# A change to a kernel

A Trainium2 kernel in Tile. Each change is traced through the code before it is run; then its result is given, and at the end why.

## The inputs

From the reference program:

~~~python
D_MODEL = 1024
BATCH = 1
SEQ = 2048
DEPTH = 1
N_MEM = 256
RMS_EPS = 1e-6
RG_HEADS = 8
RG_HEAD_DIM = 64
RG_W = RG_HEADS * RG_HEAD_DIM
CONV_WIDTH = 4
LRU_C = 8.0
DA_HEADS = 4
DA_HEAD_DIM = 64
DA_V_DIM = 2 * DA_HEAD_DIM
DA_W = DA_HEADS * DA_V_DIM
LAYER_INDEX = 1
LAMBDA_INIT = 0.8 - 0.6 * math.exp(-0.3 * (LAYER_INDEX - 1))
Q_BLOCK = 128
XA_HEADS = 4
XA_HEAD_DIM = 128
XA_W = XA_HEADS * XA_HEAD_DIM
D_MIX = RG_W + DA_W + XA_W
IN_SPLITS = [RG_W, RG_W,
             DA_HEADS * 2 * DA_HEAD_DIM, DA_HEADS * 2 * DA_HEAD_DIM,
             DA_W, DA_W,
             XA_W, XA_W]
D_IN = sum(IN_SPLITS)
kernel_name = "hymba_style_rglru_diffattn_memxattn_layer"
_first_inputs = setup_inputs
_narrow_inputs = setup_inputs
~~~

The reference program's inputs, by name, type and shape:

~~~text
x: float32 [1, 2048, 1024]
mem: float32 [1, 256, 1024]
g_pre: float32 [1024]
g_mem: float32 [1024]
w_in: float32 [1024, 4096]
w_mem_kv: float32 [1024, 1024]
conv_w: float32 [4, 512]
conv_b: float32 [512]
w_rg_a: float32 [8, 64, 64]
b_rg_a: float32 [512]
w_rg_x: float32 [8, 64, 64]
b_rg_x: float32 [512]
lru_lambda: float32 [512]
lambda_q1: float32 [64]
lambda_k1: float32 [64]
lambda_q2: float32 [64]
lambda_k2: float32 [64]
g_subln: float32 [128]
w_out: float32 [1536, 1024]
g_post: float32 [1024]
~~~

## The kernel

This version passes the check below. Parts that the changes do not touch are left out, as marked.

~~~python
import math
from contextlib import ExitStack
import concourse.bass as bass
import concourse.tile as tile
from concourse import mybir
from concourse._compat import with_exitstack
from concourse.masks import make_identity
F32 = mybir.dt.float32
F32R = mybir.dt.float32r
AF = mybir.ActivationFunctionType
ALU = mybir.AluOpType
AX = mybir.AxisListType
D = 1024
SEQ = 2048
KB = D // 128
CH = 512
NCH = SEQ // CH
NT = SEQ // 128
NMEM = 256
EPS = 1e-6
LAMBDA_INIT = 0.8 - 0.6 * math.exp(-0.3 * 0.0)
# ... lines 22 to 27 stand in the diff
    + [("qk", h, (8 + h, 12 + h)) for h in (2, 3)]
    + [("v", 1, (18, 19)), ("g", 0, (20, 21)), ("g", 1, (22, 23))]
    + [("xa", h, (28 + h, 24 + h)) for h in range(4)]
    + [("rg", b, (b, 4 + b)) for b in range(4)]
)
MEM_PAIRS = [(0, 1), (2, 3), (4, 5), (6, 7)]
V_GPRE, V_GMEM, V_CW, V_CB, V_BA, V_BX, V_LRU, V_SUB, V_N = 0, 8, 16, 32, 36, 40, 44, 48, 49
@with_exitstack
def hybrid_layer(
    ctx: ExitStack,
# ... lines 38 to 40 left out
    w_in: bass.AP,
    w_mem: bass.AP,
    w_out: bass.AP,
# ... lines 44 to 46 left out
    g_post: bass.AP,
    out: bass.AP,
):
    nc = tc.nc
    PS = bass.MemoryType.PSUM
    const = ctx.enter_context(tc.tile_pool(name="const", bufs=1))
    tiny = ctx.enter_context(tc.tile_pool(name="tiny", bufs=3))
# ... lines 54 to 63 stand in the diff
    psT = ctx.enter_context(tc.tile_pool(name="psT", bufs=2, space=PS))
    dr = ctx.enter_context(tc.tile_pool(name="dr", bufs=1, space=bass.MemoryType.DRAM))
    def f4(name, shape=(128, 1024), dt=F32, pool=p4):
        return pool.tile(list(shape), dt, tag="f4", name=name)
    def f2(name, shape=(128, 516), dt=F32):
        return p2.tile(list(shape), dt, tag="f2", name=name)
    def bigt(name, shape, dt=F32R):
        return big.tile(list(shape), dt, tag="big", name=name)
    def ps_m(name, shape=(128, 512)):
        return psM.tile(list(shape), F32, tag="M", name=name)
    def ps_s(name, shape=(128, 512)):
        return psS.tile(list(shape), F32, tag="S", name=name)
    def ps_o(name, shape=(128, 512)):
        return psO.tile(list(shape), F32, tag="O", name=name)
    def ps_t(name, shape=(128, 512)):
        return psT.tile(list(shape), F32, tag="T", name=name)
    def asf(ap):
        return ap.bitcast(F32)
    QD = [[[dr.tile([2, 128, CH], F32, name=f"QD{h}{w}{c}") for c in range(NCH)] for w in range(2)]
          for h in range(4)]
    VD = [[dr.tile([128, 2, 4, 128], F32, name=f"VD{h}{c}") for c in range(NCH)] for h in range(4)]
    GD = [[dr.tile([128, CH], F32, name=f"GD{h}{c}") for c in range(NCH)] for h in range(4)]
    YD = [[dr.tile([4, 128, 4, 128], F32, name=f"YD{g}{c}") for c in range(NCH)] for g in range(3)]
    ident = const.tile([128, 128], F32, name="ident")
    ones_r = const.tile([128, 128], F32R, name="ones_r")
    cmask = const.tile([128, 128], F32, name="cmask")
    vec = const.tile([128, V_N], F32, name="vec")
    lam_in = f2("lam_in", (128, 4, 64))
    lam_s = f2("lam_s", (128, 2, 64))
    sp = const.tile([128, 6, 4], F32, name="sp")
    nlam = const.tile([128, 1], F32, name="nlam")
# ... lines 95 to 113 left out
        nc.vector.tensor_scalar(ones_r, ident, 0.0, 1.0, op0=ALU.mult, op1=ALU.add)
    def setup2():
# ... lines 116 to 124 left out
        neg, ab, z, s1, s2, acc = (sp[:, i, :] for i in range(6))
        nc.vector.tensor_scalar_mul(neg, L, -1.0)
        nc.vector.tensor_max(ab, L, neg)
        nc.scalar.activation(z, ab, AF.Exp, scale=-1.0)
        nc.vector.tensor_scalar_add(s1, z, 2.0)
        nc.vector.reciprocal(s1, s1)
# ... lines 131 to 137 left out
        nc.vector.tensor_scalar_max(neg, neg, 0.0)
        nc.vector.tensor_add(acc, acc, neg)
        nc.vector.tensor_scalar_mul(nsp8, acc, -8.0)
# ... lines 141 to 177 stand in the diff
        nc.gpsimd.tensor_scalar(v, ss, 1.0 / n, EPS, op0=ALU.mult, op1=ALU.add)
        nc.scalar.activation(r, v, AF.Ln)
        nc.scalar.activation(r, r, AF.Exp, scale=-0.5)
        nc.gpsimd.tensor_mul(t, r, r)
        nc.gpsimd.tensor_mul(t, t, v)
        nc.gpsimd.tensor_scalar(t, t, -0.5, 1.5, op0=ALU.mult, op1=ALU.add)
        nc.gpsimd.tensor_mul(r, r, t)
    def sigmoid(o, z, nb=0.0):
        nc.scalar.activation(o, z, AF.Exp, scale=-1.0, bias=nb)
        nc.scalar.activation(o, o, AF.Ln, bias=1.0)
        nc.scalar.activation(o, o, AF.Exp, scale=-1.0)
    def norm_rows(tiles):
        n = len(tiles)
        ss = tiny.tile([128, n], F32, tag="ss", name="ss")
# ... lines 192 to 222 stand in the diff
            t = f4(name, pool=pe)
            nc.sync.dma_start(t, src[i * 128:(i + 1) * 128, :])
            ts.append(t)
        return ts
# ... lines 227 to 264 stand in the diff
                        memT[0][:, kb, :], memT[1][:, kb, :], kb == 0, kb == KB - 1)
                else:
# ... lines 267 to 272 stand in the diff
                cs = slice((p - 2) * 256, (p - 2) * 256 + 256)
# ... lines 274 to 285 stand in the diff
        if which == 0:
            nc.scalar.activation(t[:, 0], o, AF.Copy, scale=DA_SCALE)
            nc.vector.scalar_tensor_tensor(t[:, 1], o, DA_SCALE, asf(t[:, 0]), op0=ALU.mult, op1=ALU.subtract)
        else:
            nc.scalar.copy(t[:, 0], o)
            nc.vector.tensor_sub(t[:, 1], o, asf(t[:, 0]))
        nc.sync.dma_start(QD[h][which][c].rearrange("l p t -> p l t"), asf(t))
    def ev_v(hp, c, half, o):
        t = f4("vhl", (128, 2, 2, 2, 128), F32R)
        ov = o.rearrange("p (t h d) -> p h t d", t=2, h=2)
        for hh in range(2):
            nc.scalar.copy(t[:, 0, hh], ov[:, hh])
            nc.vector.tensor_sub(t[:, 1, hh], ov[:, hh], asf(t[:, 0, hh]))
        for hh in range(2):
            nc.sync.dma_start(VD[2 * hp + hh][c][:, :, 2 * half:2 * half + 2, :], asf(t[:, :, hh]))
    def ev_g(hp, c, half, o):
        t = f2("gs", (128, CH))
        sigmoid(t, o)
        nc.vector.tensor_mul(t, o, t)
        nc.sync.dma_start(GD[2 * hp + half][c], t)
    def store_y(g, k, c, y):
        nc.sync.dma_start(YD[g][c][:, :, k, :].rearrange("t p k -> p t k"),
                          y.rearrange("p (t k) -> p t k", k=128))
    def ev_xa(h, c, which, o):
        if which == 0:
            sg = f2("xag", (128, CH))
            sigmoid(sg, o)
            nc.vector.tensor_mul(sg, o, sg)
            state["xag"] = sg
            return
        sg = state.pop("xag")
# ... lines 317 to 324 stand in the diff
        for j in range(2):
            s = ps_s("xas", (128, 2, 256))
            for b in range(2):
                i = 2 * j + b
                ts = slice(i * 128, i * 128 + 128)
                mm3(s[:, b, :], q[:, 0, ts], q[:, 1, ts], kmh[:, h, :], kml[:, h, :], True, True)
            js = slice(2 * j, 2 * j + 2)
            nc.vector.tensor_reduce(out=nm[:, js], in_=s, op=ALU.max, axis=AX.X)
            nc.vector.tensor_scalar_mul(nm[:, js], nm[:, js], -XA_SCALE)
            for b in range(2):
                i = 2 * j + b
                nc.scalar.activation(P[:, i, :], s[:, b, :], AF.Exp, scale=XA_SCALE,
                                     bias=nm[:, i:i + 1], accum_out=l[:, i:i + 1])
# ... lines 338 to 361 stand in the diff
        raw = f4("rgraw", (128, 1024))
        nc.sync.dma_start(raw, w_rg)
        state["rgh"] = f4("rgh", (128, 4, 2, 128), F32R)
        state["rgl"] = f4("rgl", (128, 4, 2, 128), F32R)
        split_weight(raw, state["rgh"].rearrange("p a b c -> p (a b c)"),
                     state["rgl"].rearrange("p a b c -> p (a b c)"))
    def ev_rg(b, c, which, o):
        if which == 0:
            xr = f2("xr")
            if c == 0:
                nc.gpsimd.memset(xr[:, 0:3], 0.0)
            else:
                nc.gpsimd.tensor_copy(xr[:, 0:3], halo[:, b, :])
            nc.scalar.copy(xr[:, 3:515], o)
            if c < NCH - 1:
                nc.gpsimd.tensor_copy(halo[:, b, :], xr[:, 512:515])
            xc = f2("xc")
            cw = V_CW + 4 * b
            nc.vector.tensor_scalar(xc[:, 0:CH], xr[:, 0:CH], vec[:, cw:cw + 1], vec[:, V_CB + b:V_CB + b + 1],
                                    op0=ALU.mult, op1=ALU.add)
            for k in range(1, 4):
                nc.vector.scalar_tensor_tensor(xc[:, 0:CH], xr[:, k:k + CH], vec[:, cw + k:cw + k + 1],
                                               xc[:, 0:CH], op0=ALU.mult, op1=ALU.add)
            xh = f4("xchl", (128, 2, CH), F32R)
            nc.vector.tensor_copy(xh[:, 0], xc[:, 0:CH])
            nc.gpsimd.tensor_sub(xh[:, 1], xc[:, 0:CH], asf(xh[:, 0]))
            state["xc"] = xc, xh
            return
        xc, xh = state.pop("xc")
# ... lines 391 to 397 stand in the diff
            o = ps_s("rgo")
            mm3(o, state["rgh"][:, b, g, :], state["rgl"][:, b, g, :], xh[:, 0], xh[:, 1], True, True)
            sigmoid(ri[:, g, :], o, nbias[:, 4 * g + b:4 * g + b + 1])
        r, i = ri[:, 0, :], ri[:, 1, :]
        a = f2("rga", (128, CH))
        nc.scalar.activation(a, r, AF.Exp, scale=nsp8[:, b:b + 1])
        nc.scalar.activation(r, r, AF.Exp, scale=nsp16[:, b:b + 1])
        nc.gpsimd.tensor_mul(i, i, xc[:, 0:CH])
        nc.vector.tensor_scalar(r, r, 1.0, 1.0, op0=ALU.min, op1=ALU.subtract)
        nc.scalar.activation(r, r, AF.Ln, scale=-1.0, bias=tinyb)
        nc.scalar.activation(r, r, AF.Exp, scale=0.5)
        nc.gpsimd.tensor_mul(i, i, r)
        nc.vector.tensor_tensor_scan(r, a, i, 0.0 if c == 0 else carry[:, b:b + 1], op0=ALU.mult, op1=ALU.add)
        if c < NCH - 1:
# ... lines 412 to 417 stand in the diff
            if small:
                ks.append(f4("k2", (128, 2, CH), F32R, pw if i < 3 else p4))
                vs.append(f4("v2", (128, 2, 4, 128), F32R, pw if i < 3 else p4))
            else:
                if i % 2 == 0:
                    t = bigt("kv", (128, 4, 1024))
                ks.append(t[:, i % 2, :].rearrange("p (c t) -> p c t", c=2))
                vs.append(t[:, 2 + i % 2, :].rearrange("p (l t e) -> p l t e", l=2, t=4))
        for i in range(n):
            for l in range(2):
                nc.sync.dma_start(asf(ks[i][l * 64:(l + 1) * 64]),
                                  QD[h][1][i][l].rearrange("(c r) t -> r c t", c=2))
            nc.sync.dma_start(asf(vs[i]), VD[h][i])
        return ks, vs
    def load_q2(h, qb):
        t = f2("q2", (128, 2, 2, 128), F32R)
        cs = slice((qb % 4) * 128, (qb % 4) * 128 + 128)
        for ab in range(2):
            for l in range(2):
                rows = slice(64 * (l ^ ab), 64 * (l ^ ab) + 64)
# ... lines 438 to 606 stand in the diff
                            ot = o[:, t * 256:(t + 1) * 256]
                            steps.append((t, kb, ot, hh[:, kb, tk], hl[:, kb, tk], w[:, 0, kb % 2, :],
                                          w[:, 1, kb % 2, :]))
                    else:
# ... lines 611 to 670 stand in the diff
        g = f4("yg", (128, 2, 4, 128), F32R)
        hi, lo = g[:, 0].rearrange("p a b -> p (a b)"), g[:, 1].rearrange("p a b -> p (a b)")
        nc.scalar.copy(hi, raw)
# ... lines 674 to 694 stand in the diff
                junk = f2("junk", (128, 512))
                nc.scalar.activation(junk, o, AF.Square, accum_out=ss[:, half:half + 1])
            r = tiny.tile([128, 1], F32, tag="r3", name="r3")
            xt = f4("xres")
# ... lines 699 to 713 stand in the diff
    import concourse.tile as _tile
    from concourse import mybir as _mybir
    from concourse.bass_utils import run_bass_kernel_spmd as _run
    a = {k: _np.asarray(v) for k, v in inputs.items()}
    def pieces(w, pairs):
        w = w.reshape(4, 2, 128, -1, 128)
        return _np.stack([
            w[:, :, :, list(p), :].transpose(0, 2, 1, 3, 4).reshape(4, 128, 512) for p in pairs
        ]).reshape(-1, 128, 512)
    def cols(v, n):
        return v.reshape(n, 128).T
    w_rg = _np.zeros((128, 4, 2, 128), _np.float32)
    for g, w in enumerate((a["w_rg_a"], a["w_rg_x"])):
# ... lines 727 to 736 left out
    feeds = [
# ... lines 738 to 745 left out
        ("g_post", a["g_post"]),
    ]
    nc = _bacc.Bacc("TRN2", target_bir_lowering=False, num_devices=1)
    arrays, args = {}, []
    for name, v in feeds:
        v = _np.ascontiguousarray(v)
        arrays[f"in_{name}_dram"] = v
        args.append(nc.dram_tensor(f"in_{name}_dram", v.shape, _mybir.dt.from_np(v.dtype),
                                   kind="ExternalInput").ap())
# ... lines 755 to 760 stand in the diff
~~~

## The check

Each version is built for the chip and then run in the instruction-level simulator with its race detector on. The run must end, and the outputs must be finite and agree with the reference within bounds. A version can fail by a data race, a semaphore race, a deadlock, NaN or inf, wrong values, a read of memory that it has not written, or a refusal by the build. The simulator fills memory that was never written with NaN and refuses most reads of bytes that still belong to an earlier tile. Tile gives a tile its slot at its first write; tiles of one tag take their slots in the order in which the code first writes them, while other ready work may be reordered; a deadlock over slots is found when the kernel is built. The race detector takes semaphore waits and drains, with what follows from them, as order. Queue order serves between TensorE's matmuls and transposes, except in the row-tile case below; on another engine it does not order a compute instruction's write after an earlier compute instruction's read, whatever the distance. It also counts as data races, when nothing orders them, two engines on one PSUM bank and 32-partition quadrant, reads included; two matmuls from different row tiles of one tiling mode into one bank and quadrant; and two Pool instructions in which different Q7 cores both read or both write the same 16 partitions, the cores being counted from each operand's start partition. A wait on an engine's compute instruction covers its earlier compute instructions. Most reads of SBUF or PSUM bytes last written under another tensor's name are refused, padding included.

## Change 1, to the kernel above

~~~diff
--- before.py
+++ after.py
@@ -22,6 +22,7 @@
 XA_SCALE = 128.0 ** -0.5
 DA_SCALE = 0.125
 NEG = -1e30
+S_GAP, T_GAP = 1.6, 1.7
 PAIRS = (
     [("qk", h, (8 + h, 12 + h)) for h in (0, 1)]
     + [("v", 0, (16, 17))]
@@ -54,10 +55,10 @@
     big = ctx.enter_context(tc.tile_pool(name="big", bufs=6))
     pe = ctx.enter_context(tc.tile_pool(name="pe", bufs=6))
     pw = ctx.enter_context(tc.tile_pool(name="pw", bufs=6))
-    p4 = ctx.enter_context(tc.tile_pool(name="p4", bufs=8))
+    p4 = ctx.enter_context(tc.tile_pool(name="p4", bufs=7))
     pt_p = ctx.enter_context(tc.tile_pool(name="pt", bufs=2))
     praw = ctx.enter_context(tc.tile_pool(name="praw", bufs=3))
-    p2 = ctx.enter_context(tc.tile_pool(name="p2", bufs=7))
+    p2 = ctx.enter_context(tc.tile_pool(name="p2", bufs=9))
     psM = ctx.enter_context(tc.tile_pool(name="psM", bufs=2, space=PS))
     psS = ctx.enter_context(tc.tile_pool(name="psS", bufs=3, space=PS))
     psO = ctx.enter_context(tc.tile_pool(name="psO", bufs=1, space=PS))
@@ -141,37 +142,40 @@
         nc.vector.tensor_scalar_mul(nsp16, acc, -16.0)
         nc.vector.tensor_scalar_mul(nbias, vec[:, V_BA:V_BA + 8], -1.0)
         nc.vector.tensor_scalar_mul(gsub, vec[:, V_SUB:V_SUB + 1], 1.0 - LAMBDA_INIT)
-    clock = [0]
-    pending = []
-    def later(dt, fn):
-        pending.append([clock[0] + dt, len(pending), fn])
-    def tick():
-        clock[0] += 1
-        while True:
-            due = [p for p in pending if p[0] <= clock[0]]
-            if not due:
-                return
-            for p in due:
-                pending.remove(p)
-                p[2]()
-    def flush():
-        while pending:
-            tick()
+    now = [0.0]
+    streams = []
+    def mm(o, w, xx, start, stop):
+        nc.tensor.matmul(o, w, xx, start=start, stop=stop)
+        now[0] += max(o.free_size(), 256) / 2400.0
+    def transpose(o, i):
+        nc.tensor.transpose(o, i, ident)
+        now[0] += 0.109
+    def spawn(gen, delay=0.0):
+        streams.append([now[0] + delay, gen])
+    def pump():
+        busy = True
+        while busy:
+            busy = False
+            for st in list(streams):
+                if st[0] <= now[0]:
+                    d = next(st[1], None)
+                    if d is None:
+                        streams.remove(st)
+                    else:
+                        st[0] = now[0] + d
+                    busy = True
+    def drain(cond=None):
+        pump()
+        while streams and not (cond is not None and cond()):
+            now[0] = max(now[0], min(st[0] for st in streams))
+            pump()
     def split_weight(raw, hi, lo):
         nc.vector.tensor_copy(hi, raw)
         nc.gpsimd.tensor_sub(lo, raw, asf(hi))
-    def load_piece(src):
-        raw = praw.tile([128, 512], F32, tag="raw", name="wraw")
-        nc.sync.dma_start(raw, src)
-        return raw
-    def conv_piece(raw):
-        w = f4("wp", (128, 2, 2, 256), F32R, pw)
-        split_weight(raw, w[:, 0].rearrange("p a b -> p (a b)"), w[:, 1].rearrange("p a b -> p (a b)"))
-        return w
     def mm3(o, wh, wl, xh, xl, first, last):
-        nc.tensor.matmul(o, wh, xh, start=first, stop=False)
-        nc.tensor.matmul(o, wl, xh, start=False, stop=False)
-        nc.tensor.matmul(o, wh, xl, start=False, stop=last)
+        mm(o, wh, xh, first, False)
+        mm(o, wl, xh, False, False)
+        mm(o, wh, xl, False, last)
     def rsqrt_mean(r, ss, n):
         v = tiny.tile(list(r.shape), F32, tag="rsv", name="rsv")
         t = tiny.tile(list(r.shape), F32, tag="rst", name="rst")
@@ -192,31 +196,35 @@
         for i, p in enumerate(tiles):
             junk = f4("junk", pool=p4)
             nc.scalar.activation(junk, p, AF.Square, accum_out=ss[:, i:i + 1])
-        yield
         r = tiny.tile([128, n], F32, tag="rs", name="rs")
         rsqrt_mean(r, ss, D)
         for i, p in enumerate(tiles):
             nc.vector.tensor_scalar_mul(p, p, r[:, i:i + 1])
-        yield
     def transpose_norm(tiles, dst, gcol):
         n = len(tiles)
         for kb in range(KB):
             t = ps_t("xt", (128, n, 128))
             for i in range(n):
-                nc.tensor.transpose(t[:, i, :], tiles[i][:, kb * 128:kb * 128 + 128], ident)
+                transpose(t[:, i, :], tiles[i][:, kb * 128:kb * 128 + 128])
             tf = t.rearrange("p a b -> p (a b)")
             g = vec[:, gcol + kb:gcol + kb + 1]
             nc.scalar.activation(dst[0][:, kb, :], tf, AF.Copy, scale=g)
             nc.vector.scalar_tensor_tensor(dst[1][:, kb, :], tf, g, asf(dst[0][:, kb, :]),
                                            op0=ALU.mult, op1=ALU.subtract)
-            yield
-    def run(gen, n=None):
-        k = 0
-        for _ in gen:
-            k += 1
-            if n is not None and k >= n:
-                return True
-        return False
+            yield 0.6
+    wsrc = [w_mem[i] for i in range(16)] + [w_in[i] for i in range(64)] * 2
+    wraw, wcv = {}, {}
+    def w_load(*ids):
+        for i in ids:
+            if i < len(wsrc):
+                wraw[i] = praw.tile([128, 512], F32, tag="raw", name="wraw")
+                nc.sync.dma_start(wraw[i], wsrc[i])
+    def w_conv(*ids):
+        for i in ids:
+            if i < len(wsrc):
+                w = wcv[i] = f4("wp", (128, 2, 2, 256), F32R, pw)
+                split_weight(wraw.pop(i), w[:, 0].rearrange("p a b -> p (a b)"),
+                             w[:, 1].rearrange("p a b -> p (a b)"))
     def load_rows(src, n, name):
         ts = []
         for i in range(n):
@@ -227,38 +235,38 @@
     def new_hnT(c):
         hnT[c] = [bigt(f"hnT{c}{l}", (128, KB, CH)) for l in range(2)]
     def prep_x(c, rows):
-        yield from norm_rows(rows)
+        norm_rows(rows)
+        yield 6.0
+        new_hnT(c)
         yield from transpose_norm(rows, hnT[c], V_GPRE)
+        ready.add(c)
     hnT = {}
+    ready = set()
     setup()
     mrows = load_rows(mem, 2, "memx")
-    mraw = [load_piece(w_mem[i]) for i in range(4)]
-    new_hnT(0)
+    w_load(0, 1, 2)
     xr0 = load_rows(x, 4, "xrow")
     mT = bigt("memT", (128, 2, KB, NMEM))
     memT = [mT[:, 0], mT[:, 1]]
     setup2()
-    run(norm_rows(mrows))
-    run(transpose_norm(mrows, memT, V_GMEM))
+    norm_rows(mrows)
+    for _ in transpose_norm(mrows, memT, V_GMEM):
+        pass
+    w_conv(0, 1)
+    w_load(3)
+    w_conv(2, 3)
     kmh = f4("kmh", (128, 4, NMEM), F32R)
     kml = f4("kml", (128, 4, NMEM), F32R)
     vmh = f4("vmh", (128, 2, 512), F32R)
     vml = f4("vml", (128, 2, 512), F32R)
-    gen0 = prep_x(0, xr0)
-    wpc = [conv_piece(r) for r in mraw]
-    nraw = []
-    xr1 = None
+    spawn(prep_x(0, xr0))
     for p in range(4):
+        i0 = 4 * p
+        w_load(i0 + 4, i0 + 5)
         for half in range(2):
-            if p < 3:
-                nraw.append(load_piece(w_mem[4 * (p + 1) + 2 * half]))
-                nraw.append(load_piece(w_mem[4 * (p + 1) + 2 * half + 1]))
-            else:
-                nraw.append(load_piece(w_in[2 * half]))
-                nraw.append(load_piece(w_in[2 * half + 1]))
             o = ps_m("kv", (128, 256))
             for kb in range(KB):
-                w = wpc[kb // 2]
+                w = wcv[i0 + kb // 2]
                 if p < 2:
                     cs = slice(half * 128, half * 128 + 128)
                     mm3(o, w[:, 0, kb % 2, cs], w[:, 1, kb % 2, cs],
@@ -267,6 +275,7 @@
                     tk = slice(half * 128, half * 128 + 128)
                     mm3(o, memT[0][:, kb, tk], memT[1][:, kb, tk], w[:, 0, kb % 2, :], w[:, 1, kb % 2, :],
                         kb == 0, kb == KB - 1)
+                pump()
             if p < 2:
                 hi, lo = kmh[:, 2 * p + half, :], kml[:, 2 * p + half, :]
             else:
@@ -274,12 +283,11 @@
                 hi, lo = vmh[:, half, cs], vml[:, half, cs]
             nc.scalar.copy(hi, o)
             nc.vector.tensor_sub(lo, o, asf(hi))
-            if p == 1 and half == 0:
-                xr1 = load_rows(x[512:1024, :], 4, "xrow")
-            run(gen0, 2)
-        wpc = [conv_piece(r) for r in nraw]
-        nraw = []
-    run(gen0)
+            if half == 0:
+                w_conv(i0 + 4, i0 + 5)
+                w_load(i0 + 6, i0 + 7)
+        w_conv(i0 + 6, i0 + 7)
+    drain()
     state = {}
     def ev_qk(h, c, which, o):
         t = f4("qkhl", (128, 2, CH), F32R)
@@ -317,8 +325,8 @@
         q = f4("xaq", (128, 2, CH), F32R)
         nc.scalar.copy(q[:, 0], o)
         nc.vector.tensor_sub(q[:, 1], o, asf(q[:, 0]))
-        later(1, lambda: xa_s(h, c, q, sg))
-    def xa_s(h, c, q, sg):
+        spawn(xa_steps(h, c, q, sg), 1.6)
+    def xa_steps(h, c, q, sg):
         P = f4("xap", (128, 4, 256))
         nm = tiny.tile([128, 4], F32, tag="xam", name="xam")
         l = tiny.tile([128, 4], F32, tag="xal", name="xal")
@@ -338,24 +346,21 @@
         nc.vector.reciprocal(l, l)
         for i in range(4):
             nc.gpsimd.tensor_scalar(P[:, i, :], P[:, i, :], l[:, i:i + 1], 1.0, op0=ALU.mult, op1=ALU.mult)
-        later(1, lambda: xa_t(h, c, P, sg))
-    def xa_t(h, c, P, sg):
-        pt = []
+        yield 5.5
+        o = None
+        es = slice(h * 128, h * 128 + 128)
         for m in range(2):
             t = ps_t("xat")
             for i in range(4):
-                nc.tensor.transpose(t[:, i * 128:(i + 1) * 128], P[:, i, m * 128:(m + 1) * 128], ident)
+                transpose(t[:, i * 128:(i + 1) * 128], P[:, i, m * 128:(m + 1) * 128])
             hl = f4("xapt", (128, 2, CH), F32R)
             hi, lo = hl[:, 0, :], hl[:, 1, :]
             nc.scalar.copy(hi, t)
             nc.vector.tensor_sub(lo, t, asf(hi))
-            pt.append((hi, lo))
-        later(1, lambda: xa_v(h, c, pt, sg))
-    def xa_v(h, c, pt, sg):
-        o = ps_s("xao")
-        es = slice(h * 128, h * 128 + 128)
-        for m in range(2):
-            mm3(o, vmh[:, m, es], vml[:, m, es], pt[m][0], pt[m][1], m == 0, m == 1)
+            yield 2.0
+            if o is None:
+                o = ps_s("xao")
+            mm3(o, vmh[:, m, es], vml[:, m, es], hi, lo, m == 0, m == 1)
         nc.vector.tensor_mul(sg, o, sg)
         store_y(2, h, c, sg)
     def rg_weights():
@@ -391,7 +396,7 @@
         gs = f2("rgg", (128, CH))
         sigmoid(gs, o)
         nc.vector.tensor_mul(gs, o, gs)
-        later(1, lambda: rg_gates(b, c, xc, xh, gs))
+        spawn(rg_gates(b, c, xc, xh, gs), 2.0)
     def rg_gates(b, c, xc, xh, gs):
         ri = f4("ri", (128, 2, CH))
         for g in range(2):
@@ -412,6 +417,8 @@
             nc.gpsimd.tensor_copy(carry[:, b:b + 1], r[:, CH - 1:CH])
         nc.vector.tensor_mul(gs, r, gs)
         store_y(0, b, c, gs)
+        return
+        yield
     def load_kv(h, n, small):
         ks, vs = [], []
         for i in range(n):
@@ -438,169 +445,156 @@
                 nc.sync.dma_start(asf(t[rows, ab]),
                                   QD[h][0][qb // 4][l, :, cs].rearrange("(c r) t -> r c t", c=2))
         return t
-    def s_steps(h, pr, ks, res):
-        for b in range(2):
-            qb = 2 * pr + b
-            q2 = load_q2(h, qb)
-            kend = (qb + 1) * 128
-            nk = (kend + 511) // 512
-            nm = tiny.tile([128, 2, nk], F32, tag="nm", name="nm")
-            l = tiny.tile([128, 2, nk], F32, tag="l", name="l")
-            e = {}
-            for kc in range(nk):
-                w = min(512, kend - 512 * kc)
-                for c in range(2):
-                    s = ps_s("s")
-                    for ab in range(2):
-                        nc.tensor.matmul(s[:, 0:w], q2[:, ab, c, :], ks[kc][:, c, 0:w], start=ab == 0, stop=ab == 1)
-                    if kc == nk - 1:
-                        nc.vector.tensor_add(s[:, w - 128:w], s[:, w - 128:w], cmask)
-                    nc.vector.tensor_reduce(out=nm[:, c, kc:kc + 1], in_=s[:, 0:w], op=ALU.max, axis=AX.X, negate=True)
+    room = {"e": 6, "kv": 2, "late": False}
+    kvt = {}
+    probs = {}
+    done = set()
+    def s_stream(jobs):
+        for h, pr in jobs:
+            part = pr // 4
+            if (h, part) not in kvt:
+                small = part == 1 and h >= 2
+                while (room["kv"] < 1 + part if not small else
+                       not room["late"] or (h == 3 and (2, 7) not in done)):
+                    yield 0.5
+                if not small:
+                    room["kv"] -= 1 + part
+                kvt[h, part] = load_kv(h, 2 + 2 * part, small)
+                yield 6.0
+            ks = kvt[h, part][0]
+            P = []
+            for b in range(2):
+                qb = 2 * pr + b
+                q2 = load_q2(h, qb)
+                kend = (qb + 1) * 128
+                nk = (kend + 511) // 512
+                nm = tiny.tile([128, 2, nk], F32, tag="nm", name="nm")
+                l = tiny.tile([128, 2, nk], F32, tag="l", name="l")
+                e = {}
+                for kc in range(nk):
+                    w = min(512, kend - 512 * kc)
                     if kc % 2 == 0:
-                        e[kc // 2, c] = f4("e", pool=pe)
+                        while room["e"] < 2:
+                            yield 0.4
+                        room["e"] -= 2
+                        for c in range(2):
+                            e[kc // 2, c] = f4("e", pool=pe)
+                    for c in range(2):
+                        s = ps_s("s")
+                        for ab in range(2):
+                            mm(s[:, 0:w], q2[:, ab, c, :], ks[kc][:, c, 0:w], ab == 0, ab == 1)
+                        if kc == nk - 1:
+                            nc.vector.tensor_add(s[:, w - 128:w], s[:, w - 128:w], cmask)
+                        nc.vector.tensor_reduce(out=nm[:, c, kc:kc + 1], in_=s[:, 0:w], op=ALU.max, axis=AX.X,
+                                                negate=True)
+                        k0 = (kc % 2) * 512
+                        nc.scalar.activation(e[kc // 2, c][:, k0:k0 + w], s[:, 0:w], AF.Exp, bias=nm[:, c, kc:kc + 1],
+                                             accum_out=l[:, c, kc:kc + 1])
+                        yield S_GAP
+                f = tiny.tile([128, 2, nk], F32, tag="f", name="f")
+                if nk == 1:
+                    nc.vector.reciprocal(f, l)
+                    nc.vector.tensor_mul(f[:, 1, :], f[:, 1, :], nlam)
+                else:
+                    m = tiny.tile([128, 2, 1], F32, tag="m", name="m")
+                    r = tiny.tile([128, 2, 1], F32, tag="r", name="r")
+                    nc.vector.tensor_reduce(out=m, in_=nm, op=ALU.min, axis=AX.X)
+                    nc.vector.tensor_sub(f, m.to_broadcast([128, 2, nk]), nm)
+                    nc.scalar.activation(f, f, AF.Exp)
+                    nc.vector.tensor_mul(l, l, f)
+                    nc.vector.tensor_reduce(out=r, in_=l, op=ALU.add, axis=AX.X)
+                    nc.vector.reciprocal(r, r)
+                    nc.vector.tensor_mul(r[:, 1, :], r[:, 1, :], nlam)
+                    nc.vector.tensor_mul(f, f, r.to_broadcast([128, 2, nk]))
+                for kc in range(nk):
+                    w = min(512, kend - 512 * kc)
                     k0 = (kc % 2) * 512
-                    nc.scalar.activation(e[kc // 2, c][:, k0:k0 + w], s[:, 0:w], AF.Exp, bias=nm[:, c, kc:kc + 1],
-                                         accum_out=l[:, c, kc:kc + 1])
-                    yield
-            f = tiny.tile([128, 2, nk], F32, tag="f", name="f")
-            if nk == 1:
-                nc.vector.reciprocal(f, l)
-                nc.vector.tensor_mul(f[:, 1, :], f[:, 1, :], nlam)
-            else:
-                m = tiny.tile([128, 2, 1], F32, tag="m", name="m")
-                r = tiny.tile([128, 2, 1], F32, tag="r", name="r")
-                nc.vector.tensor_reduce(out=m, in_=nm, op=ALU.min, axis=AX.X)
-                nc.vector.tensor_sub(f, m.to_broadcast([128, 2, nk]), nm)
-                nc.scalar.activation(f, f, AF.Exp)
-                nc.vector.tensor_mul(l, l, f)
-                nc.vector.tensor_reduce(out=r, in_=l, op=ALU.add, axis=AX.X)
-                nc.vector.reciprocal(r, r)
-                nc.vector.tensor_mul(r[:, 1, :], r[:, 1, :], nlam)
-                nc.vector.tensor_mul(f, f, r.to_broadcast([128, 2, nk]))
-            for kc in range(nk):
-                w = min(512, kend - 512 * kc)
-                k0 = (kc % 2) * 512
-                e1, e2 = (e[kc // 2, c][:, k0:k0 + w] for c in range(2))
-                nc.gpsimd.tensor_scalar(e2, e2, f[:, 1, kc:kc + 1], 1.0, op0=ALU.mult, op1=ALU.mult)
-                nc.vector.scalar_tensor_tensor(e1, e1, f[:, 0, kc:kc + 1], e2, op0=ALU.mult, op1=ALU.add)
-            res[b] = [e[u, 0] for u in range((nk + 1) // 2)]
-    def t_steps(h, pr, vs, P):
-        o = ps_o("o", (128, 256))
-        prev = None
-        def pv(kp, hi, lo):
-            for k in range(2):
-                kb = 2 * kp + k
-                last = kb == 2 * pr + 1
-                cs = slice(k * 256, k * 256 + (128 if last else 256))
-                ot = o[:, 128:256] if last else o
-                v = vs[kb // 4]
-                mm3(ot, v[:, 0, kb % 4, :], v[:, 1, kb % 4, :], hi[:, cs], lo[:, cs], kb == 0, last)
-        for kp in range(pr + 1):
-            t = ps_t("pt")
-            hl = pt_p.tile([128, 2, 512], F32R, tag="pt", name="pthl")
-            hi, lo = hl[:, 0, :], hl[:, 1, :]
-            n = 0
-            for k in range(2):
-                kb = 2 * kp + k
-                ks = slice((kb % 8) * 128, (kb % 8) * 128 + 128)
-                for b in range(2):
-                    if kb <= 2 * pr + b:
-                        nc.tensor.transpose(t[:, n:n + 128], P[b][kb // 8][:, ks], ident)
-                        n += 128
-            nc.scalar.copy(hi[:, 0:n], t[:, 0:n])
-            nc.vector.tensor_sub(lo[:, 0:n], t[:, 0:n], asf(hi[:, 0:n]))
-            if prev is not None:
-                pv(*prev)
-            prev = kp, hi, lo
-            yield
-        pv(*prev)
-        A = f2("oa", (128, 2, 256))
-        gt = f2("gt", (128, 256))
+                    e1, e2 = (e[kc // 2, c][:, k0:k0 + w] for c in range(2))
+                    nc.gpsimd.tensor_scalar(e2, e2, f[:, 1, kc:kc + 1], 1.0, op0=ALU.mult, op1=ALU.mult)
+                    nc.vector.scalar_tensor_tensor(e1, e1, f[:, 0, kc:kc + 1], e2, op0=ALU.mult, op1=ALU.add)
+                P.append([e[u, 0] for u in range((nk + 1) // 2)])
+                room["e"] += len(P[-1])
+            probs[h, pr] = now[0] + 5.5, P
+    def t_stream(jobs):
+        for h, pr in jobs:
+            while (h, pr) not in probs or probs[h, pr][0] > now[0]:
+                yield 0.4
+            _, P = probs.pop((h, pr))
+            vs = kvt[h, pr // 4][1]
+            o = ps_o("o", (128, 256))
+            prev = None
+            def pv(kp, hi, lo):
+                for k in range(2):
+                    kb = 2 * kp + k
+                    last = kb == 2 * pr + 1
+                    cs = slice(k * 256, k * 256 + (128 if last else 256))
+                    ot = o[:, 128:256] if last else o
+                    v = vs[kb // 4]
+                    mm3(ot, v[:, 0, kb % 4, :], v[:, 1, kb % 4, :], hi[:, cs], lo[:, cs], kb == 0, last)
+            for kp in range(pr + 1):
+                t = ps_t("pt")
+                hl = pt_p.tile([128, 2, 512], F32R, tag="pt", name="pthl")
+                hi, lo = hl[:, 0, :], hl[:, 1, :]
+                n = 0
+                for k in range(2):
+                    kb = 2 * kp + k
+                    ks = slice((kb % 8) * 128, (kb % 8) * 128 + 128)
+                    for b in range(2):
+                        if kb <= 2 * pr + b:
+                            transpose(t[:, n:n + 128], P[b][kb // 8][:, ks])
+                            n += 128
+                nc.scalar.copy(hi[:, 0:n], t[:, 0:n])
+                nc.vector.tensor_sub(lo[:, 0:n], t[:, 0:n], asf(hi[:, 0:n]))
+                if kp % 4 == 3 or kp == pr:
+                    room["e"] += 2
+                if prev is not None:
+                    pv(*prev)
+                prev = kp, hi, lo
+                yield T_GAP
+            pv(*prev)
+            done.add((h, pr))
+            if pr in (3, 7) and not (h >= 2 and pr == 7):
+                room["kv"] += 1 + pr // 4
+            A = f2("oa", (128, 2, 256))
+            gt = f2("gt", (128, 256))
+            c, j = divmod(pr, 2)
+            nc.sync.dma_start(gt, GD[h][c][:, j * 256:j * 256 + 256])
+            nc.scalar.copy(A[:, 0, :], o)
+            nc.gpsimd.tensor_mul(A[:, 1, :], A[:, 0, :], A[:, 0, :])
+            B = f2("sq", (128, 2, 256), F32R)
+            nc.scalar.copy(B[:, 0, :], A[:, 1, :])
+            nc.gpsimd.tensor_sub(B[:, 1, :], A[:, 1, :], asf(B[:, 0, :]))
+            nc.gpsimd.tensor_mul(A[:, 0, :], A[:, 0, :], gt)
+            spawn(subln(h, pr, A, B), 4.0)
+            yield 0.5
+    def subln(h, pr, A, B):
         c, j = divmod(pr, 2)
-        nc.sync.dma_start(gt, GD[h][c][:, j * 256:j * 256 + 256])
-        nc.scalar.copy(A[:, 0, :], o)
-        nc.gpsimd.tensor_mul(A[:, 1, :], A[:, 0, :], A[:, 0, :])
-        B = f2("sq", (128, 2, 256), F32R)
-        nc.scalar.copy(B[:, 0, :], A[:, 1, :])
-        nc.gpsimd.tensor_sub(B[:, 1, :], A[:, 1, :], asf(B[:, 0, :]))
-        nc.gpsimd.tensor_mul(A[:, 0, :], A[:, 0, :], gt)
-        yield
         s = ps_t("ss", (128, 256))
-        nc.tensor.matmul(s, ones_r, B[:, 0, :], start=True, stop=False)
-        nc.tensor.matmul(s, ones_r, B[:, 1, :], start=False, stop=True)
+        mm(s, ones_r, B[:, 0, :], True, False)
+        mm(s, ones_r, B[:, 1, :], False, True)
         r = A[:, 1, :]
         nc.scalar.activation(r, s, AF.Ln, scale=1.0 / 128, bias=epsb)
         nc.scalar.activation(r, r, AF.Exp, scale=-0.5)
         nc.vector.scalar_tensor_tensor(r, A[:, 0, :], gsub, r, op0=ALU.mult, op1=ALU.mult)
         nc.sync.dma_start(YD[1][c][2 * j:2 * j + 2, :, h, :].rearrange("t p k -> p t k"),
                           r.rearrange("p (t k) -> p t k", k=128))
+        return
         yield
-    kvt = {}
-    def get_kv(h, part):
-        if (h, part) not in kvt:
-            kvt.clear()
-            kvt[h, part] = load_kv(h, 2 if part == 0 else 4, part == 1 and h >= 2)
-        return kvt[h, part]
-    def attention(jobs):
-        def n_s(pr):
-            return sum(2 * ((2 * pr + b) // 4 + 1) for b in range(2))
-        def start(h, pr):
-            ks, vs = get_kv(h, pr // 4)
-            res = {}
-            return s_steps(h, pr, ks, res), t_steps(h, pr, vs, res)
-        T = None
-        for i, (h, pr) in enumerate(jobs):
-            if T is None:
-                S, T = start(h, pr)
-                for _ in S:
-                    yield
-            nt = pr + 3
-            nj = jobs[i + 1] if i + 1 < len(jobs) else None
-            if nj is None or (nj[0] != h and nj[1] == 4 and nj[0] != 2):
-                S, T2, ns = iter(()), None, 0
-            else:
-                S, T2 = start(*nj)
-                ns = n_s(nj[1])
-            k = 0
-            for j, _ in enumerate(T):
-                yield
-                while k < (j + 1) * ns // nt:
-                    run(S, 1)
-                    k += 1
-                    yield
-            run(S)
-            T = T2
-    def count_steps(jobs):
-        return sum(sum(2 * ((2 * pr + b) // 4 + 1) for b in range(2)) + pr + 3 for _, pr in jobs)
-    def paced(gen, n_steps, n_calls):
-        st = [0, 0]
-        def call():
-            st[0] += 1
-            want = st[0] * n_steps // n_calls
-            run(gen, want - st[1]) if want > st[1] else None
-            st[1] = max(want, st[1])
-        return call
-    def project(chunks, pieces, next_w, pump, hooks):
-        npair = len(PAIRS)
+    def project(chunks, i0, hooks):
         for p, (kind, idx, cols) in enumerate(PAIRS):
             if kind == "rg" and "rgh" not in state:
                 rg_weights()
-            raws, nxt = [], []
-            def src(i):
-                if p + 1 < npair:
-                    return w_in[4 * (p + 1) + i]
-                return None if next_w is None else next_w[i]
-            more = src(0) is not None
+            ip = i0 + 4 * p
             for u in range(4):
+                hooks.get((p, u), lambda: None)()
                 c, half = chunks[u // 2], u % 2
-                hook = hooks.get((p, u))
-                if hook is not None:
-                    hook()
+                while c not in ready:
+                    drain(lambda: c in ready)
                 o = ps_m("ip")
                 hh, hl = hnT[c]
                 steps = []
                 for kb in range(KB):
-                    w = pieces[kb // 2]
+                    w = wcv[ip + kb // 2]
                     if kind == "v":
                         for t in range(2):
                             tk = slice((2 * half + t) * 128, (2 * half + t + 1) * 128)
@@ -611,60 +605,51 @@
                         cs = slice(half * 128, half * 128 + 128)
                         steps.append((0, kb, o, w[:, 0, kb % 2, cs], w[:, 1, kb % 2, cs], hh[:, kb, :], hl[:, kb, :]))
                 steps.sort(key=lambda s: s[:2])
-                for i, (_, kb, ot, wh, wl, xh, xl) in enumerate(steps):
+                for _, kb, ot, wh, wl, xh, xl in steps:
                     mm3(ot, wh, wl, xh, xl, kb == 0, kb == KB - 1)
-                    if (i + 1) % (len(steps) // 2) == 0:
-                        pump()
+                    pump()
                 {"qk": ev_qk, "v": ev_v, "g": ev_g, "xa": ev_xa, "rg": ev_rg}[kind](idx, c, half, o)
-                if more:
-                    if u < 2:
-                        raws += [load_piece(src(2 * u)), load_piece(src(2 * u + 1))]
-                    if u in (1, 2):
-                        nxt.append(conv_piece(raws[u - 1]))
-                tick()
-            if more:
-                nxt += [conv_piece(raws[2]), conv_piece(raws[3])]
-            pieces = nxt
-        return pieces
-    gens = []
-    def pump_prep():
-        if gens:
-            if not run(gens[0], 2):
-                gens.pop(0)
-    def start_prep(c, rows):
-        def go():
-            new_hnT(c)
-            gens.append(prep_x(c, rows() if callable(rows) else rows))
-        return go
+                if u == 0:
+                    w_load(ip + 4, ip + 5)
+                elif u == 1:
+                    w_conv(ip + 4)
+                    w_load(ip + 6)
+                elif u == 2:
+                    w_conv(ip + 5)
+                    w_load(ip + 7)
+            w_conv(ip + 6, ip + 7)
+    def load_x(c):
+        return load_rows(x[c * CH:(c + 1) * CH, :], 4, "xrow")
+    spawn(prep_x(1, load_x(1)))
     xr3 = []
-    hooksA = {
-        (0, 0): start_prep(1, xr1),
-        (2, 0): start_prep(2, lambda: load_rows(x[1024:1536, :], 4, "xrow")),
-        (5, 0): lambda: xr3.extend(load_rows(x[1536:2048, :], 4, "xrow")),
-    }
-    pieces = project((0, 1), wpc, [w_in[i] for i in range(4)], pump_prep, hooksA)
-    new_hnT(3)
-    gens.append(prep_x(3, xr3))
-    jobsB = [(h, pr) for h in range(4) for pr in range(4)] + [(h, pr) for h in (0, 1) for pr in range(4, 8)]
-    jobsC = [(h, pr) for h in (2, 3) for pr in range(4, 8)]
-    att = attention(jobsB + jobsC)
-    pumpB = paced(att, count_steps(jobsB), 128)
-    run(gens.pop())
-    project((2, 3), pieces, None, pumpB, {})
-    flush()
+    room["e"] = 0
+    project((0, 1), 16, {
+        (2, 0): lambda: spawn(prep_x(2, load_x(2))),
+        (5, 0): lambda: xr3.extend(load_x(3)),
+    })
+    spawn(prep_x(3, xr3))
+    jobs = [(h, pr) for h in range(4) for pr in range(4)] + [(h, pr) for h in range(4) for pr in range(4, 8)]
+    def start_attention():
+        room["e"] = 6
+        spawn(s_stream(jobs))
+        spawn(t_stream(jobs))
+    project((2, 3), 80, {(0, 2): start_attention})
     wout = {}
+    room["late"] = True
     def load_wout(grp):
         t = [bigt("wout", (128, 4, D)) for _ in range(2)]
         for kb in range(4):
             for j in range(2):
                 cs = slice(j * 512, (j + 1) * 512)
-                split_weight(load_piece(w_out[4 * grp + kb, :, cs]), t[0][:, kb, cs], t[1][:, kb, cs])
+                raw = praw.tile([128, 512], F32, tag="raw", name="woraw")
+                nc.sync.dma_start(raw, w_out[4 * grp + kb, :, cs])
+                split_weight(raw, t[0][:, kb, cs], t[1][:, kb, cs])
         wout[grp] = t
     load_wout(0)
     load_wout(2)
-    load_wout(1)
-    gp = f4("gp")
-    nc.sync.dma_start(gp, g_post.unsqueeze(0).to_broadcast([128, D]))
+    gp = [f2("gp", (128, 512)) for _ in range(2)]
+    for j in range(2):
+        nc.sync.dma_start(gp[j], g_post[j * 512:(j + 1) * 512].unsqueeze(0).to_broadcast([128, 512]))
     def y_granule(tt, grp):
         raw = praw.tile([128, 512], F32, tag="raw", name="yraw")
         nc.sync.dma_start(raw, YD[grp][tt // 4][tt % 4])
@@ -674,21 +659,24 @@
         nc.gpsimd.tensor_sub(lo, raw, asf(hi))
         return g
     grans = {}
+    GRP = (0, 2, 1)
     def out_proj(tts):
         for tt in tts:
             res = f4("res")
             ss = tiny.tile([128, 2], F32, tag="oss", name="oss")
-            gs = {g: grans.pop((tt, g)) if (tt, g) in grans else y_granule(tt, g) for g in (0, 2, 1)}
+            gs = {g: grans.pop((tt, g)) if (tt, g) in grans else y_granule(tt, g) for g in GRP}
             for half in range(2):
                 cs = slice(half * 512, half * 512 + 512)
                 o = ps_m("po")
-                for gi, grp in enumerate((0, 2, 1)):
+                for gi, grp in enumerate(GRP):
+                    if grp not in wout:
+                        drain(lambda: (1, 7) in done)
+                        load_wout(1)
                     g, wt = gs[grp], wout[grp]
                     for kb in range(4):
                         mm3(o, g[:, 0, kb, :], g[:, 1, kb, :], wt[0][:, kb, cs], wt[1][:, kb, cs],
                             gi == 0 and kb == 0, gi == 2 and kb == 3)
-                        if kb % 2 == 1:
-                            yield
+                        pump()
                     if half == 1 and tt + 1 in tts:
                         grans[tt + 1, grp] = y_granule(tt + 1, grp)
                 nc.vector.tensor_copy(res[:, cs], o)
@@ -699,15 +687,14 @@
             nc.sync.dma_start(xt, x[tt * 128:(tt + 1) * 128, :])
             nc.gpsimd.tensor_add(ss[:, 0:1], ss[:, 0:1], ss[:, 1:2])
             rsqrt_mean(r, ss[:, 0:1], D)
-            nc.vector.scalar_tensor_tensor(res, res, r, gp, op0=ALU.mult, op1=ALU.mult)
+            for j in range(2):
+                cs = slice(j * 512, (j + 1) * 512)
+                nc.vector.scalar_tensor_tensor(res[:, cs], res[:, cs], r, gp[j], op0=ALU.mult, op1=ALU.mult)
             nc.gpsimd.tensor_add(xt, xt, res)
             nc.sync.dma_start(out[tt * 128:(tt + 1) * 128, :], xt)
-    pumpC = paced(att, count_steps(jobsC), 8 * 12)
-    for _ in out_proj(range(0, 8)):
-        pumpC()
-    run(att)
-    for _ in out_proj(range(8, 16)):
-        pass
+    out_proj(range(0, 8))
+    drain()
+    out_proj(range(8, 16))
 def kernel(**inputs):
     import numpy as _np
     import concourse.bacc as _bacc
@@ -755,6 +742,7 @@
     args.append(nc.dram_tensor("out_0_dram", (SEQ, D), _mybir.dt.from_np(_np.dtype("float32")),
                                kind="ExternalOutput").ap())
     with _tile.TileContext(nc) as tc:
-        hybrid_layer(tc, *args)
+        with tc.manual_schedule(engines={mybir.EngineType.PE}):
+            hybrid_layer(tc, *args)
     r = _run(nc, [arrays], core_ids=[0])
     return r.results[0]["out_0_dram"].reshape(1, SEQ, D)
~~~

### Trace

1. The diff in order:
 - Adds `S_GAP, T_GAP`.
 - `p4` goes from 8 to 7 slots and `p2` from 7 to 9.
 - `later/tick/flush` becomes a clock `now` with `streams`, `spawn`, `pump` and `drain`; `mm` and `transpose` advance the clock.
 - Weight pieces go through `w_load/w_conv` (`praw` 3 slots, `pw` 6).
 - `prep_x` becomes a stream that calls `new_hnT(c)` (tag "big", 6 slots) and sets `ready`.
 - The memory projection pumps streams; xa and rg follow-ups become `xa_steps` and `rg_gates`.
 - Attention becomes `s_stream`, `t_stream` and `subln` with counters `room`, `probs` and `done`.
 - `project` takes a piece offset; `gp` becomes two `f2` tiles.
 - `out_proj` loads `wout[1]` late; the PE order becomes manual.

2. `big`, 6 slots. `memT` takes one, hnT0 two and hnT1 two, which makes five. hnT2 is spawned at hook (2,0), after every reader of `memT` has been emitted, so its seventh tile reuses a slot whose reads precede it. hnT3 follows project (0,1), so hnT0 and hnT1 are finished. Then hnT2 and hnT3 hold four, and `room["kv"]` of 2 matches the two remaining. A part-0 load builds one tile and a part-1 load two, as `-= 1 + part` says. `wout[0]` and `wout[2]` take the four hnT slots, and `wout[1]` follows `(1, 7) in done`. The counts agree.

3. `pe`, 6 slots. `memx` takes 2 and xr0 takes 4. Does an `e` tile start while xr3 still has four? Prep 3 wakes 6 µs after its norm, at about the 9th pump of project (2,3), counting the two `mm3` of the pending `rg_gates`; each `qk` unit has 8 pumps of 0.64 µs. At hook (0,2), pump 16 has passed and the eight transposed blocks are emitted. `s_stream` first yields 6.0 for `load_kv`, while `drain(lambda: c in ready)` finishes prep 3 within a few steps of 0.6. The xr3 readers are therefore emitted before the first `e`. That one closes by the pacing.

4. Weight pieces. `w_load(0,1,2)` fills `praw`; `w_conv(0,1)` pops two, `w_load(3)` adds one, `w_conv(2,3)` pops both. In the loop two loads precede two conversions. Ids run 16 to 79, then 80 to 143, and `len(wsrc)` is 16 + 64·2 = 144, so the last `w_load(ip+4)` is skipped. `pw` has six slots: four current pieces plus the two converted at u=1 and u=2. The last two conversions come after the last matmul of the pair. This closes.

5. DRAM order. Are chunk 2 and 3 rows of VD read before they are emitted? The part-0 jobs have 24 S steps per head, 96 in all, at 1.6 µs or more, plus four 6 µs loads: at least 178 µs of clock, of which attention matmuls account for about 80. The projection thus advances nearly 100 µs, past pair 2 (`v`, 0), which ends near 61 µs. `GD[0][2]` (pair 6, u=0, near 128 µs) is needed only after another load, twelve S steps and 5.5 µs. The margin holds by estimate.

6. `p4`, now 7 slots: who holds one for how long? All `f4` calls without a pool argument use `pool=p4`, tag "f4". Before the projection: `kmh`, `kml`, `vmh`, `vml`, four tiles. They are read by `xa_steps` in both projections (`mm3(s[:, b, :], ..., kmh[:, h, :], ...)` and `vmh[:, m, es]`), so the first projection cannot free them: the xa pairs of project (2,3) read them later. That leaves three slots.

7. First xa pairs: `xaq`, `xap`, then `xapt`. Three slots suffice for one chain: P is written while q is still read, and `xapt` is written while P is read. Chains must follow one another, yet three slots carry each.

8. First rg pair, p=12 of project (0,1). `if kind == "rg" and "rgh" not in state: rg_weights()` runs once. It writes `rgraw`, `rgh` and `rgl`: 4 + 3 = 7, exactly full. `rgraw` is freed after `split_weight`. No printed line pops `rgh` or `rgl`, and project (2,3) skips `rg_weights` and reads `state["rgh"]` again, so both stay live to its last rg pair. Held now: four memory tiles and two gate weights, six of seven.

9. u=0 of that pair: `xh = f4("xchl", (128, 2, CH), F32R)`, written by `nc.vector.tensor_copy(xh[:, 0], ...)`. It takes the seventh slot. u=1 spawns `rg_gates(b, c, xc, xh, gs)`. There `ri = f4("ri", (128, 2, CH))` is first written by the sigmoid of g=0, after `mm3(o, state["rgh"]..., xh[:, 0], xh[:, 1], ...)`.

10. Can `ri` take the slot that `xh` gives up? `xh` is released after its last reader, the `mm3` of g=1. Does that `mm3` come without `ri`? It writes an `rgo` tile of psS, which has 3 buffers, so the matmuls themselves may be issued for g=1 before the first sigmoid writes `ri`. The deferral to a stream does not alter this: the PE order is g=0 then g=1, and both need only `xh` and a psS bank. So `xh` could be released first, and `ri[:, 0]` then written. A third reader remains to be tested: none, since `i*xc` uses `xc` of `p2`.

11. Step 10 leaves the rg chain able to run with one slot only if no tile is first written between. Is there one? u=2 writes a new `xchl` for chunk 1. `rg_gates` has delay 2.0, under one unit of 5.12 µs, so `ri` is emitted inside u=2, before the second `xchl` in code. Order: xchl, ri, xchl, ri. Each follows its predecessor's last reader, so one slot works here.

12. Second projection, xa pairs, still with `rgh` and `rgl` held: one free slot. `ev_xa` writes `xaq`. In `xa_steps`, `P = f4("xap", ...)` is first written by the Exp of j=0; q is read by j=0 and j=1 into two `xas` tiles (psS, 3 buffers), so q can end first. Then P holds the slot. For m=0 the transposes fill `t`, and `nc.scalar.copy(hi, t)` first writes `xapt`. P is still read by the m=1 transposes into a second psT tile, but the PE order is manual: after m=0's transposes comes `mm3(o, vmh[:, m, es], ..., hi, lo, ...)` of m=0, emitted after `yield 2.0` and before the m=1 transposes.

13. Follow it: `mm3` of m=0 needs `hi` and `lo`, hence a slot for `xapt`. The six others are held by `kmh`, `kml`, `vmh`, `vml`, `rgh` and `rgl`, all with later readers. The seventh is P, released only after the m=1 transposes. Those stand behind that `mm3` on the PE, whose order `manual_schedule(engines={mybir.EngineType.PE})` fixes. `xapt` waits for P, P for the m=1 transposes, and those for `xapt`. With eight slots `xapt` had one beside P. This is a cycle over slots on any schedule that keeps PE program order.

14. Weighing: bank, DRAM and `big` accounting close. The `p4` cut leaves one slot in the second projection's xa pairs, where two must be live at once. The cycle is certain and is found when the kernel is built, before any simulated value. The forecast is a deadlock.

Verdict before the run: it deadlocks (chance of passing: 6 in 100).

### Result

The version deadlocked.

~~~text
DeadlockException: Deadlock detected!
Tile wp_3380 (needed by I-3381, InstTensorCopy from kernel.py::173) is waiting for a slot of tag 'f4' of pool 'pw' (bufs=6); all of that tag's slots are held by wp_3010, wp_3080, wp_3133, wp_3136, wp_3271, wp_3345.
Tile wraw_3452 (needed by I-3453, InstDMACopy from kernel.py::221) is waiting for a slot of tag 'raw' of pool 'praw' (bufs=3); all of that tag's slots are held by wraw_3274, wraw_3348, wraw_3450.
Tile xchl_3214 (needed by I-3215, InstTensorCopy from kernel.py::391) is waiting for a slot of tag 'f4' of pool 'p4' (bufs=7); all of that tag's slots are held by kmh_328, kml_329, rgh_3141, rgl_3142, vmh_330, vml_331, xap_3155.
If the tiles on a line above must be live at the same time, raise bufs= for their tag or give some of them another tag.
  line 744, in kernel: with _tile.TileContext(nc) as tc:
~~~

## Trying a fix

All 7 `p4` slots are held: `kmh`, `kml`, `vmh`, `vml`, `rgh_3141`, `rgl_3142` and `xap_3155`. The last `xa_steps` chain starts 1.6 after pair 11, so P is written after `rg_weights()`. `xchl_3214` then waits for P before the chain's `xapt`; P needs the m=1 transposes, which stand on the PE behind the m=0 `mm3` that reads `xapt`. The `wp` and `wraw` lines follow. The stream delays, the manual PE order and `p4` at 7 set it off. Eight slots would still be one short (P, `xchl`, `xapt` beside six). The chain must end before the gate weights load. Steps 12 and 13 show the sister fault in project (2,3): `rgh` and `rgl` kept across its xa pairs. Loading them again per projection frees both slots, with `p2` kept at 9.

~~~diff
--- before.py
+++ after.py
@@ -364,4 +364,5 @@
         nc.vector.tensor_mul(sg, o, sg)
         store_y(2, h, c, sg)
+        done.add(("xa", h, c))
     def rg_weights():
         raw = f4("rgraw", (128, 1024))
@@ -583,5 +584,6 @@
     def project(chunks, i0, hooks):
         for p, (kind, idx, cols) in enumerate(PAIRS):
-            if kind == "rg" and "rgh" not in state:
+            if kind == "rg" and idx == 0:
+                drain(lambda: ("xa", 3, chunks[1]) in done)
                 rg_weights()
             ip = i0 + 4 * p
~~~

The xa chains now have three free slots in both projections, and `xaq`, `xap` and `xapt` need no more. The drain ends them before `rgraw`, `rgh` and `rgl` take those three; `xchl` and `ri` then alternate in the slot that `rgraw` leaves. No space is added, and every q, v and g piece is emitted before the drain lets attention run on. The risk is a later fault over slots of `p2`, `pe` or `p4` in attention or `out_proj`, not yet shown by a run. Chance of passing: 66 in 100.

The patched version passed the check.

The run confirms that the two hunks together close the fault for the check; neither was tested alone, and the patched version was not run on a chip. The patch cures the fault. The try names `p4` at 7 among what set it off, but by its own count of eight slots the cut is not needed for the deadlock at the first rg pair: the deferred chain and the fixed PE order suffice there. The patch gives up the overlap of the last memory-attention chain with the first rg pair in both projections, and loads and splits `w_rg` a second time. The step 13 cycle was mended unseen, as no run had reported it.

## Why change 1 failed

Two tiles of one tag that must be live together need two slots, and a fixed engine order may not put the release of one behind a reader of a tile that can get its slot only after that release. Before the change, `p4` had eight slots, the PE order was free, and `xa_t` emitted both transposes before `xa_v` read either `xapt`. P could thus be released with no `xapt` written.

On a chip. The build stops while the instructions are being ordered, so no program exists and nothing reaches a chip.

The trace in hindsight. The mechanism in steps 12 and 13 is right: P held, `xapt` without a slot, PE order fixed. The place is not the one where the build stopped: the waiting tile is `xchl_3214`, close by id to `rgh_3141`, which `rg_weights()` writes only once, at the first rg pair of the first projection.

Step 8's "exactly full" and "six of seven" omit the last chain's `xaq`, still pending through its 1.6 delay. Step 9's "takes the seventh slot" is false, since `xap_3155` holds it. Step 11's "one slot works here" fails for the same reason: none is free. Step 14 repeats the later place.

The second-projection cycle follows from the code but no run reported it. The patched version lacks it, because the gate weights are loaded again at the first rg pair of each projection. Its pass shows no fault in the orders that steps 3 and 5 argued from their estimates, though it does not confirm the times themselves.

To carry over. When a change cuts a pool's slots, defers work into streams or fixes an engine's order, count the tag's live tiles where one phase's delayed chain overlaps the next phase's allocations, and check whether a fixed PE order puts a tile's release behind a reader of a tile that can get a slot only after that release.
